# A change to a kernel

A Trainium2 kernel in Tile. Each change is traced through the code before it is run; then its result is given, and at the end why.

## The inputs

From the reference program:

~~~python
D_MODEL = 1024
BATCH = 1
SEQ = 2048
DEPTH = 1
DEC_BATCH = 8
DEC_SEQ = 1
PAST_LEN = 512
PAGE_SIZE = 128
D_MIX = D_MODEL
D_ATT = D_MIX // 2
D_CHK = D_MIX - D_ATT
HEAD_DIM = 64
N_HEADS = D_ATT // HEAD_DIM
CHUNK = 128
CH_GROUP = 128
N_GROUPS = D_CHK // CH_GROUP
Q_BLOCK = 128
EPS = 1e-6
SCALE = HEAD_DIM ** -0.5
SPLIT_IDX = (D_ATT, 2 * D_ATT, 3 * D_ATT, 3 * D_ATT + N_HEADS, 4 * D_ATT + N_HEADS,
             4 * D_ATT + N_HEADS + D_CHK, 4 * D_ATT + N_HEADS + 2 * D_CHK)
D_IN = 4 * D_ATT + N_HEADS + 3 * D_CHK
kernel_name = 'hymba_fox_chunk_gmlp_decode_step'
_drawn_inputs = setup_inputs
def setup_inputs(seed: int = 0) -> dict:
    key = jax.random.key(seed)
    ks = jax.random.split(key, 16)
    f32 = jnp.float32
    n_pages = PAST_LEN // PAGE_SIZE
    n_used = DEC_BATCH * n_pages
    n_phys = n_used + (n_used + 3) // 4
    nrm = jax.random.normal
    x_prompt = nrm(ks[0], (BATCH, SEQ, D_MODEL), f32)
    x_sample = nrm(ks[1], (DEC_BATCH, DEC_SEQ, D_MODEL), f32)
    cache_k = nrm(ks[2], (DEPTH, n_phys, PAGE_SIZE, N_HEADS, HEAD_DIM), f32)
    cache_v = nrm(ks[3], (DEPTH, n_phys, PAGE_SIZE, N_HEADS, HEAD_DIM), f32)
    cache_logf = jax.nn.log_sigmoid(3.0 + nrm(ks[4], (DEPTH, n_phys, PAGE_SIZE, N_HEADS), f32))
    page_table = jax.random.permutation(ks[5], n_phys)[:n_used].reshape(DEC_BATCH, n_pages).astype(jnp.int32)
    g_norm = 1.0 + 0.02 * nrm(ks[6], (DEPTH, D_MODEL), f32)
    w_in = nrm(ks[7], (DEPTH, D_MODEL, D_IN), f32) * D_MODEL ** -0.5
    b_f = 3.0 + 0.5 * nrm(ks[8], (DEPTH, N_HEADS), f32)
    g_q = 1.0 + 0.02 * nrm(ks[9], (DEPTH, HEAD_DIM), f32)
    g_k = 1.0 + 0.02 * nrm(ks[10], (DEPTH, HEAD_DIM), f32)
    g_v = 1.0 + 0.02 * nrm(ks[11], (DEPTH, D_CHK), f32)
    w_s = nrm(ks[12], (DEPTH, N_GROUPS, CHUNK, CHUNK), f32) * CHUNK ** -0.5
    b_s = 1.0 + 0.1 * nrm(ks[13], (DEPTH, N_GROUPS, CHUNK), f32)
    w_out = nrm(ks[14], (DEPTH, D_MIX, D_MODEL), f32) * D_MIX ** -0.5
    return {'x_prompt': x_prompt, 'x_sample': x_sample, 'cache_k': cache_k, 'cache_v': cache_v,
            'cache_logf': cache_logf, 'page_table': page_table, 'g_norm': g_norm, 'w_in': w_in,
            'b_f': b_f, 'g_q': g_q, 'g_k': g_k, 'g_v': g_v, 'w_s': w_s, 'b_s': b_s, 'w_out': w_out}
def setup_inputs(seed=0):
    import zlib
    import numpy as np
    out = dict(_drawn_inputs(seed))
    spreads = {}
    factors = {'cache_logf': 3.08, 'g_norm': 2.721, 'g_q': 25.047, 'g_v': 7.463}
    for name, (base, spread) in spreads.items():
        noise = np.random.default_rng([zlib.crc32(name.encode()), seed]).standard_normal(out[name].shape)
        drawn = base * np.exp(spread * noise) if base else spread * noise
        out[name] = __import__('jax').numpy.asarray(drawn.astype(out[name].dtype))
    for name, factor in factors.items():
        out[name] = (out[name] * factor).astype(out[name].dtype)
    return out
~~~

## The kernel

This version passes the check below. Parts that the changes do not touch are left out, as marked.

~~~python
from contextlib import ExitStack
from itertools import chain
import concourse.bass as bass
import concourse.tile as tile
from concourse import bass_utils, mybir
from concourse.masks import make_identity
from concourse._compat import with_exitstack
F32 = mybir.dt.float32
F32R = mybir.dt.float32r
BF16 = mybir.dt.bfloat16
I32 = mybir.dt.int32
AF = mybir.ActivationFunctionType
ALU = mybir.AluOpType
AX = mybir.AxisListType
PSUM = bass.MemoryType.PSUM
DRAM = bass.MemoryType.DRAM
P = 128
SEQ = 2048
D = 1024
KT = D // P
NT = SEQ // P
NH = 8
HD = 64
NG = 4
EPS = 1e-6
SCALE = HD ** -0.5
BIG = 1e30
DB = 8
NPG = 4
D_IN = 3592
OQ, OK, OV, OF = 0, 512, 1024, 1536
OZA, OU, OGV, OZC = 1544, 2056, 2568, 3080
NCP = 2
FILL = 0.41
FILL7 = 0.42
LAG = 6400.0
AVB = 4
NPAIR = 3
WK = 10
FGAP = 1500.0
NSC = 2
NTP = 3
NAV = 2
KB0 = (0, 4, 12, 24)
QCS = (0, 1, 2, 3)
DSUM = 4
AHEAD = 0.6
QLEAD = 3
PRE = 1.2
DEC = (3300, 10000, 8000, 28000)
DSTART = 2
OAHEAD = 2
KORDER = (4, 5, 6, 7, 0, 1, 2, 3)
WOENG = ('act',)
OFIRST = 1
PAIRS = (14,)
KSTART = 8
PACE = 800.0
SSTART = 10000.0
NBET = 2
GLAG = 2500.0
RLAG = 2800.0
LAG2 = [0.0] * 14 + [1500.0, 6000.0]
TLAG = 1300.0
TLAG0 = 1300.0
ACLAG = 5000.0
@with_exitstack
def hymba_step(ctx, tc, x_prompt, x_sample, cache_k, cache_v, cache_logf, page_table, g_norm, w_in,
# ... lines 69 to 84 left out
    lfs_out = logf_sample[0].rearrange("b s h -> (b s) h")
    gvs_out = gv_sample[0].rearrange("b s g c -> (b s) (g c)")
    ck = cache_k[0].rearrange("n p h d -> n p (h d)")
    cv = cache_v[0].rearrange("n p h d -> n p (h d)")
    clf = cache_logf[0]
    const = ctx.enter_context(tc.tile_pool(name="const", bufs=1))
    big = ctx.enter_context(tc.tile_pool(name="big", bufs=16))
    med = ctx.enter_context(tc.tile_pool(name="med", bufs=11))
    wk = ctx.enter_context(tc.tile_pool(name="wk", bufs=WK))
    sm = ctx.enter_context(tc.tile_pool(name="sm", bufs=12))
    dr = ctx.enter_context(tc.tile_pool(name="dr", bufs=1, space=DRAM))
    cnt = [0]
    def tname(t):
        cnt[0] += 1
        return f"{t}_{cnt[0]}"
    def s8(dt=F32, t="s8"):
        return big.tile([P, 2048], dt, tag="s8", name=tname(t))
    def s4(dt=F32, t="s4"):
        return med.tile([P, D], dt, tag="s4", name=tname(t))
    def raw2():
        return med.tile([P, 512], F32, tag="raw", bufs=3, name=tname("raw"))
    def s2(dt=F32, t="s2"):
        return wk.tile([P, 512], dt, tag="t2", name=tname(t))
    def small(n):
        return sm.tile([P, 8], F32, tag="sm", name=tname("sm"))[:, :n]
    pool_of = {}
    def bank(tag, n=512):
        pool, bufs = pool_of[tag]
        return pool.tile([P, n], F32, tag=tag, bufs=bufs, name=tname(tag))
    class Pe:
        clock = 0.0
        waiting = []
        given = 0
        decode, side, steps = 1e12, 1e12, None
    def pe(ns):
        Pe.clock += ns
    def later(ns, fn):
        Pe.given += 1
        Pe.waiting.append((Pe.clock + ns, Pe.given, fn))
        Pe.waiting.sort(key=lambda w_: w_[:2])
    def pump(all_=False):
        while Pe.waiting and (all_ or Pe.waiting[0][0] <= Pe.clock):
            Pe.waiting.pop(0)[2]()
        if not all_ and Pe.clock >= Pe.side:
            m = next(mgen)
            mdone[0] += m
            Pe.side = Pe.clock + PACE if mdone[0] < AHEAD * MT else 1e12
        if not all_ and Pe.clock >= Pe.decode:
            Pe.decode = Pe.clock + (next(Pe.steps, None) or 1e12)
    def mm(out, lhsT, rhs, start, stop, ns):
        nc.tensor.matmul(out, lhsT, rhs, start=start, stop=stop)
        pe(ns)
    def transpose(out, in_, idn):
        nc.tensor.transpose(out, in_, idn)
        pe(109)
    ctx.enter_context(tc.manual_schedule(engines={mybir.EngineType.PE}))
    zero1 = const.tile([P, 1], F32, name="zero1")
    nc.vector.memset(zero1, 0.0)
    nc.scalar.activation(sm.tile([P, 8], F32, tag="sm", name="junk0")[:, :1], zero1, AF.Square, bias=zero1)
    ident = const.tile([P, P], F32, name="ident")
    make_identity(nc, ident)
    identb = const.tile([P, P], BF16, name="identb")
# ... lines 147 to 151 left out
    maskb = const.tile([P, 2, P], BF16, name="maskb")
# ... lines 153 to 158 left out
    mhalf = const.tile([P, 8], F32, name="mhalf")
    nc.gpsimd.memset(mhalf, -0.5)
    pt_sb = const.tile([1, DB * NPG], I32, name="pt_sb")
    gT = const.tile([P, KT], F32, name="gT")
    nc.scalar.dma_start(gT, g_norm[0].rearrange("(k p) -> p k", p=P), allow_slow_non_contiguous=True)
    gqk = const.tile([P, 2, HD], F32, name="gqk")
    bfb = const.tile([P, NH], F32, name="bfb")
    gvT = const.tile([P, NG], F32, name="gvT")
    bsb = const.tile([P, NG, P], F32, name="bsb")
    w00 = const.tile([DB, NG], F32, name="w00")
    fz_all = const.tile([P, NT, NH], F32, name="fz_all")
    last = const.tile([NH, 4], F32, name="last")
    kbias = const.tile([P, NH, 40], F32, name="kbias")
    qref = const.tile([P, NH, 4], F32, name="qref")
    wst = s4(F32R, "wst").rearrange("s (g t) -> s g t", g=NG)
    hTs = const.tile([P, KT, 40], F32R, name="hTs")
    qk_hi = dr.tile([2 * 512, SEQ], F32, name="qk_hi")
    qk_lo = dr.tile([2 * 512, SEQ], F32, name="qk_lo")
    v_st = dr.tile([SEQ, 512], F32, name="v_st")
    mixT = dr.tile([512, SEQ], F32, name="mixT")
    mT = dr.tile([512, SEQ], F32, name="mT")
    zT = dr.tile([512, SEQ], F32, name="zT")
    aT = dr.tile([512, SEQ], F32, name="aT")
    cT = dr.tile([NH, SEQ], F32, name="cT")
    rT = dr.tile([NH, SEQ], F32, name="rT")
    p_s = dr.tile([DB, D_IN], F32, name="p_s")
    q_s = dr.tile([DB, 512], F32, name="q_s")
    kept = dr.tile([P, 512], F32, name="kept")
    ones_d = dr.tile([2, SEQ], F32, name="ones_d")
    mrow = dr.tile([NH, 2, SEQ], F32, name="mrow")
    lastd = dr.tile([NH, 4], F32, name="lastd")
    tiny = dr.tile([3, DB, NH], F32, name="tiny")
    def rstd_of(ss, n, rows, inv_n):
        r = small(n)[:rows]
        nc.gpsimd.tensor_scalar(r, ss, inv_n, EPS, op0=ALU.mult, op1=ALU.add)
        nc.gpsimd.tensor_tensor(r, r, mhalf[:rows, :n], op=ALU.pow)
        return r
    def split(hi, lo, src, eng):
        if eng == "act":
            nc.scalar.copy(hi, src)
        elif eng == "dve":
            nc.vector.tensor_copy(hi, src)
        else:
            nc.gpsimd.tensor_scalar(hi, src, 1.0, 0.0, op0=ALU.mult, op1=ALU.add)
        nc.vector.tensor_tensor(lo, src, hi.bitcast(F32), op=ALU.subtract)
    def split_weights(hi, lo, src, g, eng):
        if eng == "act":
            nc.scalar.activation(hi, src, AF.Copy, scale=g)
        else:
            nc.gpsimd.tensor_scalar(hi, src, g, 0.0, op0=ALU.mult, op1=ALU.add)
        nc.vector.scalar_tensor_tensor(lo, src, g, hi.bitcast(F32), op0=ALU.mult, op1=ALU.subtract)
    def log_sigmoid(out, z, rows, n, take):
        a, b, c, e = (take(n)[:rows] for _ in range(4))
        nc.vector.tensor_scalar(a, z, -1.0, None, op0=ALU.mult)
        nc.vector.tensor_tensor(a, a, z, op=ALU.min)
        nc.scalar.activation(e, a, AF.Exp, bias=zero1[:rows])
        yield
        nc.vector.tensor_scalar(b, e, 2.0, None, op0=ALU.add)
        nc.vector.reciprocal(b, b)
        yield
        nc.vector.tensor_tensor(b, b, e, op=ALU.mult)
        nc.vector.tensor_tensor(a, b, b, op=ALU.mult)
        yield
        nc.vector.tensor_scalar(c, a, 1.0 / 17.0, None, op0=ALU.mult)
        nc.vector.tensor_scalar(b, b, 2.0, None, op0=ALU.mult)
        for k in range(15, 1, -2):
            nc.vector.scalar_tensor_tensor(c, c, 1.0 / k, a, op0=ALU.add, op1=ALU.mult)
            if k % 4 == 1:
                yield
        nc.vector.scalar_tensor_tensor(c, c, 1.0, b, op0=ALU.add, op1=ALU.mult)
        yield
        nc.vector.scalar_tensor_tensor(out, z, 0.0, c, op0=ALU.min, op1=ALU.subtract)
    def load_unit(segs, raws=None, between=None):
        n = sum(m for _, m in segs)
        out = []
# ... lines 234 to 247 left out
    def norm_tile(xa, xv, rows=P):
        nc.sync.dma_start(xv, xa)
        junk = wk.tile([P, D], BF16, tag="t2", name=tname("junk"))[:rows]
        ss = small(1)[:rows]
        nc.scalar.activation(junk, xv, AF.Square, bias=zero1[:rows], accum_out=ss)
        r = rstd_of(ss, 1, rows, 1.0 / D)
        nc.vector.tensor_scalar(xv, xv, r, None, op0=ALU.mult)
        return xv
    xpair = {}
    def norm_prompt(i):
        if i < NT - 4:
            if i % 2 == 0:
                xpair[i // 2] = s8(t="xp")
            xv = xpair[i // 2][:, (i % 2) * D:(i % 2 + 1) * D]
        else:
            xv = s4(t="xt")
        return norm_tile(x[i * P:(i + 1) * P], xv)
# ... lines 265 to 278 left out
    def turn_sample(hv):
        pt = bank("tp")
        for k in range(KT):
            transpose(pt[:, k * DB:(k + 1) * DB], hv[:, k * P:(k + 1) * P], ident[:DB, :DB])
        p3 = pt[:, :KT * DB].rearrange("p (k t) -> p k t", k=KT)
        nc.vector.memset(hTs.bitcast(F32), 0.0)
        split(hTs[:, :, 0:DB], hTs[:, :, 32:32 + DB], p3, "act")
    def together(*gens):
        gens = list(gens)
        while gens:
            for g in list(gens):
                if next(g, None) is None:
                    gens.remove(g)
                else:
                    pump()
    def tok_products(unit, n, i):
        t = slice((i % 4) * P, (i % 4 + 1) * P)
        po = bank("acc")
        for k in range(KT):
            wh, wl = unit[k]
            hi, lo = (a[:, k % 4, t] for a in hT[i // 4][k // 4])
            mm(po[:, :n], hi, wh, k == 0, False, n * 0.422)
            mm(po[:, :n], hi, wl, False, False, n * 0.422)
            mm(po[:, :n], lo, wh, False, k == KT - 1, n * 0.422)
            yield 1
        return po
# ... lines 305 to 314 left out
        c0 = 0
# ... lines 316 to 318 left out
    def norm_factors(src, n, width, rows=P):
        sq = s2(t="sq")[:rows, :n * width]
        nc.scalar.activation(sq, src, AF.Square, bias=zero1[:rows])
        ss = small(n)[:rows]
        nc.vector.tensor_reduce(ss, sq.rearrange("p (n d) -> p n d", n=n), axis=AX.X, op=ALU.add)
        return rstd_of(ss, n, rows, 1.0 / width)
    def scaled(src, r, n, width, rows=P):
        o = s2(t="nrm")[:rows]
        ov = o[:, :n * width].rearrange("p (n d) -> p n d", n=n)
        nc.vector.tensor_tensor(ov, src.rearrange("p (n d) -> p n d", n=n),
                                r.unsqueeze(2).to_broadcast([rows, n, width]), op=ALU.mult)
        return o, ov
    def mul_g(ov, a, b, gap, width, rows=P):
        nc.vector.tensor_tensor(ov[:, a:b], ov[:, a:b], gap.unsqueeze(1).to_broadcast([rows, b - a, width]),
                                op=ALU.mult)
    def qkv_tile(u, unit, i):
# ... lines 335 to 341 left out
        if m:
            r = norm_factors(po[:, :m * HD], m, HD)
            cols = m * HD
            f0 = hs[0] * HD
            def scale():
                o, ov = scaled(po[:, :m * HD], r, m, HD)
                if nq:
# ... lines 349 to 353 left out
                def turn():
                    pt = bank("tp")
                    for j in range(m // 2):
                        transpose(pt[:, j * P:(j + 1) * P], o[:, j * P:(j + 1) * P], ident)
                    hi, lo = s2(F32R, "qkh")[:, :cols], s2(F32R, "qkl")[:, :cols]
                    split(hi, lo, pt[:, :cols], "act")
                    for src, dst in ((hi, qk_hi), (lo, qk_lo)):
                        nc.sync.dma_start(dst[f0:f0 + cols, t0:t0 + P].rearrange("(j p) t -> p j t", p=P),
                                          src.rearrange("p (j t) -> p j t", t=P).bitcast(F32))
# ... lines 363 to 373 left out
    def gv_tile(unit, i):
        po = yield from tok_products(unit, 512, i)
        r = norm_factors(po, NG, P)
        hi, lo = s2(F32R, "gvh"), s2(F32R, "gvl")
        def scale():
            o, _ = scaled(po, r, NG, P)
            split(hi, lo, o, "act")
# ... lines 381 to 398 left out
    def feat_steps(po, unit, f0, cp):
        for k in range(KT):
            wh, wl = unit[k]
            a, b = wh[:, f0:f0 + P], wl[:, f0:f0 + P]
            hi, lo = (t[:, k % 4] for t in hT[cp][k // 4])
            mm(po, a, hi, k == 0, False, 216)
            mm(po, a, lo, False, False, 216)
            mm(po, b, hi, False, k == KT - 1, 216)
            yield 648
    def twice_silu(po):
        th, sz = s2(t="th"), s2(t="sz")
        nc.scalar.activation(th, po, AF.Tanh, bias=zero1, scale=0.5)
        nc.vector.scalar_tensor_tensor(sz, th, 1.0, po, op0=ALU.add, op1=ALU.mult)
        return sz
    def cols_of(t, f, cp):
        return t[f * P:(f + 1) * P, cp * 512:(cp + 1) * 512]
    def u_steps(unit, f0, f, cp, tag, mx):
        nc.sync.dma_start(mx, cols_of(mixT, f, cp))
        po = bank(tag)
        yield from feat_steps(po, unit, f0, cp)
        nc.vector.scalar_tensor_tensor(mx, mx, 0.5, po, op0=ALU.mult, op1=ALU.mult)
    def zc_steps(unit, f0, f, cp, tag, mx):
        po = bank(tag)
        yield from feat_steps(po, unit, f0, cp)
        sz = twice_silu(po)
        nc.gpsimd.tensor_tensor(mx, mx, sz, op=ALU.mult)
        nc.sync.dma_start(cols_of(mT, f, cp), mx)
    def za_steps(unit, f0, f, cp, tag):
        po = bank(tag)
        yield from feat_steps(po, unit, f0, cp)
        nc.sync.dma_start(cols_of(zT, f, cp), twice_silu(po))
    def gates():
        css = []
        on = s2(t="on")[:8]
        nc.vector.memset(on, 1.0)
        nc.sync.dma_start(ones_d.rearrange("r (n t) -> (r n) t", n=4), on)
        ones8 = s2(t="ones8")[:NH]
        nc.vector.memset(ones8, 1.0)
        lf = s2(t="lf")[:, :NT * NH]
        lf3 = lf.rearrange("p (n h) -> p n h", h=NH)
        steps = log_sigmoid(lf, fz_all.rearrange("p n h -> p (n h)"), P, NT * NH, lambda n: s2(t="lsig")[:, :n])
        def step():
            if next(steps, 1) is None:
                later(GLAG, step)
            else:
                nc.sync.dma_start(lf_out.rearrange("(n p) h -> p n h", p=P), lf3, allow_slow_non_contiguous=True)
                later(3000, turn)
        def turn():
            for b in range(4):
                pt = bank("tp")
                for j in range(4):
                    transpose(pt[:NH, j * P:(j + 1) * P], lf3[:, 4 * b + j], ident)
                lT, cs = s2(t="lT")[:NH], s2(t="cs")[:NH]
                nc.scalar.copy(lT, pt[:NH])
                nc.vector.tensor_tensor_scan(cs, ones8, lT, 0.0 if b == 0 else last[:, b - 1:b],
                                             op0=ALU.mult, op1=ALU.add)
                nc.vector.tensor_copy(last[:, b:b + 1], cs[:, 511:512])
                nc.sync.dma_start(cT[:, b * 512:(b + 1) * 512], cs)
                css.append(cs)
            later(8000, turn_back)
        def turn_back():
            nc.sync.dma_start(lastd, last)
            nc.vector.memset(qref, 0.0)
            nc.sync.dma_start(qref[:, :, 1:4], lastd[:, 0:3].partition_broadcast(P),
                              allow_slow_non_contiguous=True)
            pt = bank("tp")
            for n in range(NT):
                transpose(pt[:, n * NH:(n + 1) * NH], css[n // 4][:, (n % 4) * P:(n % 4 + 1) * P], ident[:NH, :NH])
            cK = pt[:, :NT * NH].rearrange("p (n h) -> p h n", h=NH)
            for c in range(4):
                o, n = KB0[c], 4 * c + 4
                nc.vector.tensor_tensor(kbias[:, :, o:o + n], qref[:, :, c:c + 1].to_broadcast([P, NH, n]),
                                        cK[:, :, :n], op=ALU.subtract)
        later(GLAG, step)
    B = DB
    BH = DB * NH
    am_s = dr.tile([B, D], F32, name="am_s")
    z_s = dr.tile([B, 512], F32, name="z_s")
    o_s = dr.tile([B, NPG, NH * 576], F32, name="o_s")
    def silu2(z):
        th = s2(t="th")[:B]
        nc.scalar.activation(th, z, AF.Tanh, bias=zero1[:B], scale=0.5)
        nc.vector.scalar_tensor_tensor(th, th, 1.0, z, op0=ALU.add, op1=ALU.mult)
        return th
    def from_ps(o, n=512):
        t = s2(t="ps")[:B, :n]
        nc.sync.dma_start(t, p_s[:, o:o + n])
        return t
    def decode_gate():
        gvp = from_ps(OGV)
        gvn, _ = scaled(gvp, norm_factors(gvp, NG, P, rows=B), NG, P, rows=B)
        gvb = s2(t="gvb")[:B]
        nc.sync.dma_start(gvb, g_v[0].partition_broadcast(B))
        nc.vector.tensor_tensor(gvn, gvn, gvb, op=ALU.mult)
        nc.sync.dma_start(gvs_out, gvn)
        m2 = s2(t="m2")[:B]
        m3 = m2.rearrange("p (g c) -> p g c", g=NG)
        nc.vector.tensor_tensor(m3, gvn.rearrange("p (g c) -> p g c", g=NG),
                                w00.unsqueeze(2).to_broadcast([B, NG, P]), op=ALU.mult)
        nc.vector.tensor_tensor(m3, m3, bsb[:B, :, 0:1].to_broadcast([B, NG, P]), op=ALU.add)
        nc.vector.scalar_tensor_tensor(m2, m2, 0.5, from_ps(OU), op0=ALU.mult, op1=ALU.mult)
        nc.vector.tensor_tensor(m2, m2, silu2(from_ps(OZC)), op=ALU.mult)
        nc.sync.dma_start(am_s[:, 512:], m2)
        nc.sync.dma_start(z_s, silu2(from_ps(OZA)))
# ... lines 503 to 533 left out
    def page_loads(b, gs, jobs):
        prev = dmas.pop(0)
        for g in gs:
            at = pt_sb[0:1, b * NPG + g:b * NPG + g + 1]
            with (tc.issue_after(prev.ins) if prev is not None else ExitStack()):
                reg = nc.sync.value_load(at, min_val=0, max_val=n_phys - 1)
            for src, dst in jobs:
                ins = nc.sync.dma_start(dst(g), src[bass.ds(reg, 1)].rearrange("o p f -> (o p) f"))
        dmas.append(ins)
    def gates_and_scores(t):
        return (t[:, i * NPG * BH:(i + 1) * NPG * BH].rearrange("p (n m) -> p n m", n=NPG) for i in range(2))
    def decode_scores():
        keep = s2(t="keep")
        lfp, sc = gates_and_scores(keep)
        for b in range(B):
            hs = slice(b * NH, (b + 1) * NH)
            qb = s2(t="qb")
            nc.sync.dma_start(qb, q_s[b].partition_broadcast(P))
            for g in range(NPG):
                kb = s2(t="kb")
                page_loads(b, (g,), [(ck, lambda g: kb), (clf, lambda g: lfp[:, g, hs])])
                nc.gpsimd.tensor_tensor(kb, kb, qb, op=ALU.mult)
                nc.vector.tensor_reduce(sc[:, g, hs], kb.rearrange("p (n d) -> p n d", n=NH), axis=AX.X, op=ALU.add)
                yield DEC[0]
        nc.sync.dma_start(kept, keep)
    def decode_attention():
        keep = s8(t="keep")
        nc.sync.dma_start(keep[:, :512], kept)
        lfp, sc = gates_and_scores(keep)
        prT = keep[:, 512:896].rearrange("p (n m) -> p n m", n=NPG)
        nc.vector.memset(prT[:, :, BH:], 0.0)
        yield 5000
        one, lfT, cc = (s2(t=t)[:BH] for t in ("one", "lfT", "cc"))
        nc.vector.memset(one, 1.0)
        pt = bank("tp")
        for g in range(NPG):
            transpose(pt[:BH, g * P:(g + 1) * P], lfp[:, g], ident)
        nc.scalar.copy(lfT, pt[:BH])
        nc.vector.tensor_tensor_scan(cc, one, lfT, 0.0, op0=ALU.mult, op1=ALU.add)
        pt = bank("tp")
        for g in range(NPG):
            transpose(pt[:BH, g * P:(g + 1) * P], sc[:, g], ident)
        lg = s2(t="lg")[:BH]
        nc.vector.tensor_tensor(lg, cc, pt[:BH], op=ALU.add)
        own = small(8)[:BH]
        nc.sync.dma_start(own[:, 0:1], tiny[0].rearrange("b (h o) -> (b h) o", o=1))
        nc.sync.dma_start(own[:, 1:2], tiny[1].rearrange("b (h o) -> (b h) o", o=1))
        nc.vector.tensor_tensor(own[:, 0:1], own[:, 0:1], own[:, 1:2], op=ALU.add)
        nc.vector.tensor_tensor(own[:, 0:1], own[:, 0:1], cc[:, 511:512], op=ALU.add)
        nc.vector.tensor_reduce(own[:, 2:3], lg, axis=AX.X, op=ALU.min)
        nc.vector.tensor_tensor(own[:, 2:3], own[:, 2:3], own[:, 0:1], op=ALU.min)
        nc.scalar.activation(lg, lg, AF.Exp, bias=own[:, 2:3], scale=-1.0, accum_out=own[:, 3:4])
        nc.scalar.activation(own[:, 4:5], own[:, 0:1], AF.Exp, bias=own[:, 2:3], scale=-1.0)
        nc.vector.tensor_tensor(own[:, 5:6], own[:, 3:4], own[:, 4:5], op=ALU.add)
        nc.vector.reciprocal(own[:, 6:7], own[:, 5:6])
        nc.vector.tensor_scalar(lg, lg, own[:, 6:7], None, op0=ALU.mult)
        nc.vector.tensor_tensor(own[:, 7:8], own[:, 4:5], own[:, 6:7], op=ALU.mult)
        nc.sync.dma_start(tiny[2].rearrange("b (h o) -> (b h) o", o=1), own[:, 7:8])
        yield DEC[1]
        pt = bank("tp")
        for g in range(NPG):
            transpose(pt[:, g * BH:(g + 1) * BH], lg[:, g * P:(g + 1) * P], ident[:BH, :BH])
        nc.scalar.copy(prT[:, :, :BH], pt[:, :NPG * BH].rearrange("p (n m) -> p n m", n=NPG))
        for b in range(B):
            hs = slice(b * NH, (b + 1) * NH)
            vb = s8(t="vb").rearrange("p (g f) -> p g f", g=NPG)
            page_loads(b, range(NPG), [(cv, lambda g: vb[:, g])])
            def summed(b=b, vb=vb):
                po = bank("tp")
                for g in range(NPG):
                    mm(po[g * 32:(g + 1) * 32], prT[:, g, b * NH:b * NH + 32], vb[:, g], True, True, 216)
                t = s2(t="ob")
                nc.scalar.copy(t, po)
                for g in range(NPG):
                    nc.sync.dma_start(o_s[b, g, :NH * 512].rearrange("(n f) -> n f", n=NH), t[g * 32:g * 32 + NH])
            later(DEC[3], summed)
            yield DEC[2]
    def decode_out():
        am = s4(t="am")[:B]
        a2 = am[:, :512]
        nc.sync.dma_start(am[:, 512:], am_s[:, 512:])
        prs = small(NH)[:B]
        nc.sync.dma_start(prs, tiny[2])
        nc.vector.tensor_tensor(a2.rearrange("p (n d) -> p n d", n=NH),
# ... lines 618 to 628 left out
        pt = bank("tp")
# ... lines 630 to 650 left out
    def fill_weights(o):
        hi, lo = (s4(F32R, t).rearrange("p (k f) -> p k f", k=KT) for t in ("fh", "fl"))
        for half in range(2):
            raw = raw2().rearrange("p (k f) -> p k f", k=4)
            nc.sync.dma_start(raw, w[half * 512:(half + 1) * 512, o:o + P].rearrange("(k p) f -> p k f", p=P))
            for k in range(4):
                kk = 4 * half + k
                nc.gpsimd.tensor_scalar(raw[:, k], raw[:, k], gT[:, kk:kk + 1], 0.0, op0=ALU.mult, op1=ALU.add)
            sl = slice(4 * half, 4 * half + 4)
            nc.gpsimd.tensor_scalar(hi[:, sl], raw, 1.0, 0.0, op0=ALU.mult, op1=ALU.add)
            nc.gpsimd.tensor_tensor(lo[:, sl], raw, hi[:, sl].bitcast(F32), op=ALU.subtract)
        return [(hi[:, k], lo[:, k]) for k in range(KT)]
    def filler():
# ... lines 664 to 683 left out
        for cp in range(NCP, 4):
            mx = s2(t="mxu")
            yield from u_steps(units[0], 0, f, cp, "fl", mx)
            yield 0
            yield from zc_steps(units[1], 0, f, cp, "fl", mx)
            if cp == 3:
                break
            yield 0
            while "k2" not in heads.get(NH - 1, {}):
                yield -1
            load_out_weights(0)
    def fillers():
        yield from filler()
        load_out_weights(1)
        yield from out_tiles()
    fgen = fillers()
    debt, hold = [0.0], [0.0]
    def fill(ns):
        debt[0] += ns
        while debt[0] > 0 and Pe.clock >= hold[0]:
            got = next(fgen, None)
            if got is None or got < 0:
                debt[0] = 0.0
                return
            if got == 0:
                hold[0] = Pe.clock + FGAP
            debt[0] -= got
    def load_keys(h):
        k1, nb = s8(F32R, "k1"), s8(t="nb")
        b = 512 + h * HD
        nc.sync.dma_start(k1[:HD].bitcast(F32), qk_hi[b:b + HD])
        nc.sync.dma_start(k1[HD:].bitcast(F32), qk_lo[b:b + HD])
        nc.sync.dma_start(nb, cT[h].partition_broadcast(P))
        return dict(h=h, k1=k1, nb=nb)
    def load_values(hd):
        k2 = s8(F32R, "k2")
        h = hd["h"]
        b = 512 + h * HD
        nc.sync.dma_start(k2[:HD].bitcast(F32), qk_hi[b:b + HD])
        nc.sync.dma_start(k2[HD:HD + 2].bitcast(F32), ones_d)
        if h % 2 == 0:
            vst = s8(t="vst").rearrange("p (n e) -> p n e", e=P)
            nc.sync.dma_start(vst, v_st[:, h * HD:(h + 2) * HD].rearrange("(n p) e -> p n e", p=P))
            hd["vp"] = vst
        else:
            hd["vp"] = heads[h - 1]["vp"]
        hd.update(k2=k2, vst=hd["vp"][:, :, (h % 2) * HD:(h % 2 + 1) * HD])
    def pieces(nk):
        n = (nk + 511) // 512
        if nk % n == 0 and (nk // n) % 2 == 0 and nk // n >= 256:
            return [(a * (nk // n), nk // n) for a in range(n)]
        return [(a * 512, min(512, nk - a * 512)) for a in range(n)]
    def load_queries(h, c):
        while (h, c) not in shifted:
            if next(mgen, None) is None:
                pump(all_=True)
        t = s4(F32R, "q2")
        a, cs = h * HD, slice(c * 512, (c + 1) * 512)
        nc.sync.dma_start(t[:HD, :512].bitcast(F32), qk_hi[a:a + HD, cs])
        nc.sync.dma_start(t[HD:, :512].bitcast(F32), qk_hi[a:a + HD, cs])
        nc.sync.dma_start(t[:HD, 512:].bitcast(F32), qk_lo[a:a + HD, cs])
        nc.sync.dma_start(t[HD:HD + 2, 512:].bitcast(F32), mrow[h, :, cs])
        return t
    def load_hi(h, c):
        t = s4(F32R, "q1")
        a, cs = h * HD, slice(c * 1024, (c + 1) * 1024)
        nc.sync.dma_start(t[:HD].bitcast(F32), qk_hi[a:a + HD, cs])
        nc.sync.dma_start(t[HD:].bitcast(F32), qk_hi[a:a + HD, cs])
        return t
    def maxima(hd):
        h = hd["h"]
        mn = sm.tile([P, NT], F32, tag="mn", bufs=2, name=tname("mn"))
        nxt = load_hi(h, 0)
        for c in range(2):
            q = nxt
            if c == 0:
                nxt = load_hi(h, 1)
            for i in range(8 * c, 8 * c + 8):
                part = small(4)
                cut = pieces((i + 1) * P)
                for n, (c0, m) in enumerate(cut):
                    sp = bank("tp")[:, :m]
                    end = n == len(cut) - 1
                    mm(sp, q[:, (i % 8) * P:(i % 8 + 1) * P], hd["k1"][:, c0:c0 + m], True, not end, max(m, 256) * 0.422)
                    if end:
                        mm(sp[:, m - P:], identb, maskb[:, 0], False, True, 56)
                    nc.vector.tensor_tensor_reduce(out=sp, in0=sp, in1=hd["nb"][:, c0:c0 + m], scale=1.0,
                                                   scalar=(3.0e38 if n == 0 else part[:, n - 1:n]),
                                                   op0=ALU.add, op1=ALU.min,
                                                   accum_out=mn[:, i:i + 1] if end else part[:, n:n + 1])
                    yield m * 0.422
                if i % 4 == 3:
                    shifts(h, i // 4, mn)
    shifted = set()
    def shifts(h, c, mn):
        mx = sm.tile([P, 2, 4], F32R, tag="mx", bufs=2, name=tname("mx"))
        m4 = mn[:, 4 * c:4 * c + 4]
        md = small(4)
        nc.vector.tensor_scalar(md, m4, -1.0, qref[:, h, c:c + 1], op0=ALU.mult, op1=ALU.add)
        nc.vector.tensor_copy(mx[:, 0], md)
        nc.vector.tensor_tensor(mx[:, 1], md, mx[:, 0].bitcast(F32), op=ALU.subtract)
        def turn():
            shifted.add((h, c))
            pt = bank("tp")
            transpose(pt[:8, :P], mx.rearrange("p r n -> p (r n)").bitcast(F32), ident)
            t = s2(t="mt")[:8, :P]
            nc.scalar.copy(t, pt[:8, :P])
            for r in range(2):
                nc.sync.dma_start(mrow[h, r, c * 512:(c + 1) * 512].rearrange("(n p) -> n p", p=P), t[4 * r:4 * r + 4])
        later(1500, turn)
    avq = []
    def run_av(keep):
        while len(avq) > keep:
            avq.pop(0)()
    due = {}
    nt = [0]
    qload = {}
    def flush(slot, fn=None):
        if slot in due and fn in (None, due[slot]):
            due.pop(slot)()
    def values(hd):
        h = hd["h"]
        for at, c in enumerate(QCS):
            q = qload.pop((h, c))
            acc = accs[at % 2]
            st = {}
            for kt in range(4 * c + 4):
                if kt == 4 * c + 4 - QLEAD:
                    to = (h, QCS[at + 1]) if at < 3 else (h + 1, QCS[0])
                    if to[0] < NH:
                        qload[to] = load_queries(*to)
                n0 = max(0, kt - 4 * c) * P
                ns = max(512 - n0, 256) * 0.422
                sp = bank("sc")
                ks = slice(kt * P, (kt + 1) * P)
                mm(sp[:, n0:], hd["k1"][:, ks], q[:, n0:512], True, False, ns)
                if kt >= 4 * c:
                    mm(sp[:, n0:n0 + P], identb, maskb[:, 1], False, False, 56)
                mm(sp[:, n0:], hd["k2"][:HD + 2, ks], q[:HD + 2, 512 + n0:], False, True, ns)
                if kt == 0:
                    flush(at % 2)
                p = ring[nt[0] % len(ring)]
                nt[0] += 1
                nc.scalar.activation(p[:, n0:], sp[:, n0:], AF.Exp, bias=kbias[:, h, KB0[c] + kt:KB0[c] + kt + 1], scale=-1.0)
                if kt == 0:
                    p0 = p
                elif kt == 1:
                    if n0:
                        nc.gpsimd.memset(p[:, :n0], 0.0)
                        n0 = 0
                    nc.gpsimd.tensor_tensor(acc, p0, p, op=ALU.add)
                else:
                    eng = nc.vector if kt % DSUM == DSUM - 1 else nc.gpsimd
                    eng.tensor_tensor(acc[:, n0:], acc[:, n0:], p[:, n0:], op=ALU.add)
                def step(kt=kt, p=p, n0=n0, acc=acc, c=c, st=st, at=at):
                    if kt == 0:
                        st["av"] = bank("av")
                    av, fin = st["av"], kt == 4 * c + 3
                    e = kt % 2
                    mm(av[e * HD:(e + 1) * HD, n0:], hd["vst"][:, kt], p[:, n0:], kt < 2, kt >= 4 * c + 2,
                       (512 - n0) * 0.844)
                    if fin:
                        t = s2(t="at")
# ... lines 847 to 849 left out
                        def add_up():
                            pt = bank("tp")
                            for j in range(4):
                                transpose(pt[:, j * P:(j + 1) * P], acc[:, j * P:(j + 1) * P], ident)
                            rs = small(4)
                            nc.vector.tensor_reduce(rs, pt.rearrange("p (j k) -> p j k", j=4), axis=AX.X, op=ALU.add)
                            nc.vector.reciprocal(rs, rs)
                            def done():
                                pt = bank("tp")
                                transpose(pt[:4, :P], rs, ident)
                                t = s2(t="rt")[:4, :P]
                                nc.scalar.copy(t, pt[:4, :P])
                                nc.sync.dma_start(rT[h, c * 512:(c + 1) * 512].rearrange("(n p) -> n p", p=P), t)
                                if h == NH - 1:
                                    finished[0] += 1
                                    for i in range(OFIRST if finished[0] == 1 else 0):
                                        prepare(i)
                            later(2000, done)
                        due[at % 2] = add_up
                        later(ACLAG, lambda: flush(at % 2, add_up))
                avq.append(step)
                c0 = Pe.clock
                if kt % AVB == AVB - 1:
                    run_av(AVB)
                yield 2 * ns + Pe.clock - c0
    MT = 17408 * 0.422
    VT = 17408 * 0.422 * 4
    heads = {}
    def all_maxima():
        for h in range(NH):
            yield from maxima(heads[h])
            if h + 1 < NH:
                load_values(heads[h + 1])
    wo_hl = {}
    def load_out_weights(f):
        for n, k in enumerate(KORDER):
            if n % 2 == 0:
                t = s8(F32R, "wo")
            hi, lo = (t[:, (2 * (n % 2) + r) * 512:(2 * (n % 2) + r + 1) * 512] for r in range(2))
            raw = raw2()
            nc.sync.dma_start(raw, wo[k * P:(k + 1) * P, f * 512:(f + 1) * 512])
            split(hi, lo, raw, WOENG[n % len(WOENG)])
            wo_hl[k, f] = hi, lo
    def rows_of(t, t0):
        return t[:, t0:t0 + P].rearrange("(k p) t -> p k t", p=P)
# ... lines 895 to 898 left out
        m4, r4 = (s2(t=t).rearrange("p (k t) -> p k t", k=4) for t in ("m4", "r4"))
# ... lines 900 to 912 left out
    def out_products(i, hi, lo, tags):
        xy = s4(t="xy")
        nc.sync.dma_start(xy, x[i * P:(i + 1) * P])
        for f in range(2):
# ... lines 917 to 925 left out
            if i == NT - 1:
                nc.scalar.dma_start(y[i * P:(i + 1) * P, fs], xy[:, fs])
        if i < NT - 1:
            nc.scalar.dma_start(y[i * P:(i + 1) * P], xy)
    finished = [0]
    ins = {}
    def prepare(i):
        if i < NT and i not in ins and finished[0] > i // 4:
            ins[i] = out_inputs(i)
    last_phase = [False]
    def out_tiles():
        am = gs = None
        for i in range(NT):
            prepare(i)
            while i not in ins :
                yield -1
                prepare(i)
            for n in range(1, OAHEAD + 1):
                prepare(i + n)
            if i == DSTART:
                Pe.decode, Pe.steps = Pe.clock, decode_attention()
                decode_gate()
            if i == 13:
                for _ in Pe.steps:
                    pass
                pump(all_=True)
                am = decode_out()
            if i == 14:
# ... lines 954 to 956 left out
            if i == 14:
                next(gs, None)
    mgen = all_maxima()
    mdone = [0.0]
    SEGS = [[(0, 384)], [(384, 384)], [(768, 384)], [(1152, 392)],
            [(OGV, 512)], [(OU, 256), (OZC, 256)], [(OU + 256, 256), (OZC + 256, 256)], [(OZA, 512)]]
    WID = [sum(m for _, m in s) for s in SEGS]
    order = [3, 0, 1, 2, 4, 5, 6, 7]
    with ExitStack() as p1:
        psa = p1.enter_context(tc.tile_pool(name="psa", bufs=2, space=PSUM, reuse_waits="tile"))
        pool_of.update(acc=(psa, 4), tp=(psa, 2), pm=(psa, 2))
# ... lines 968 to 987 left out
        def mix_weights():
            wsp = bank("tp")
            for g in range(NG):
                transpose(wsp[:, g * P:(g + 1) * P], wsr[:, g * P:(g + 1) * P], ident)
            wsp3 = wsp.rearrange("s (g t) -> s g t", g=NG)
            split(wst[:, :, :P], wst[:, :, P:], wsp3, "act")
# ... lines 994 to 1045 left out
    psb = ctx.enter_context(tc.tile_pool(name="psb", bufs=1, space=PSUM, reuse_waits="tile"))
    pool_of.update(sc=(psb, NSC), tp=(psb, NTP), av=(psb, NAV), fl=(psb, 1))
    ring = []
    for t in [s8(t="p")] + [s4(t="p") for _ in range(NPAIR)]:
        ring += [t[:, a:a + 512] for a in range(0, t.shape[1], 512)]
    accs = [s2(t="acc") for _ in range(2)]
    Pe.side = 1e12
    while mdone[0] < AHEAD * MT:
        c = next(mgen)
        mdone[0] += c
        fill(c * PRE)
        pump()
    qload[0, QCS[0]] = load_queries(0, QCS[0])
    for h in range(NH):
        if h + 1 < NH:
            heads[h + 1] = load_keys(h + 1)
        vdone = 0.0
        for c in values(heads[h]):
            vdone += c
            fill(c * (FILL if h < NH - 1 else FILL7))
            pump()
            while mdone[0] / MT < min(h + vdone / VT + AHEAD, NH):
                m = next(mgen, None)
                if m is None:
                    mdone[0] = NH * MT
                    break
                mdone[0] += m
                fill(m * (FILL if h < NH - 1 else FILL7))
                pump()
    run_av(0)
    pump(all_=True)
    hold[0] = 0.0
    last_phase[0] = True
    for _ in fgen:
        pump()
_INS = ['x_prompt', 'x_sample', 'cache_k', 'cache_v', 'cache_logf', 'page_table', 'g_norm', 'w_in',
        'b_f', 'g_q', 'g_k', 'g_v', 'w_s', 'b_s', 'w_out']
_OUTS = [((1, 2048, 1024), 'float32'), ((8, 1, 1024), 'float32'), ((1, 1, 2048, 8, 64), 'float32'),
         ((1, 1, 2048, 8, 64), 'float32'), ((1, 1, 2048, 8), 'float32'), ((1, 8, 1, 8, 64), 'float32'),
         ((1, 8, 1, 8, 64), 'float32'), ((1, 8, 1, 8), 'float32'), ((1, 8, 1, 4, 128), 'float32')]
def kernel(**inputs):
# ... lines 1087 to 1093 left out
    for name in _INS:
        a = _np.ascontiguousarray(inputs[name])
        arrays[f"in_{name}_dram"] = a
        args.append(nc.dram_tensor(f"in_{name}_dram", a.shape, _mybir.dt.from_np(a.dtype), kind="ExternalInput").ap())
    for i, (shape, dtype) in enumerate(_OUTS):
        dt = _mybir.dt.from_np(_np.dtype(dtype))
        args.append(nc.dram_tensor(f"out_{i}_dram", shape, dt, kind="ExternalOutput").ap())
# ... lines 1101 to 1105 left out
~~~

## The check

Each version is built for the chip and then run in the instruction-level simulator with its race detector on. The run must end, and the outputs must be finite and agree with the reference within bounds. A version can fail by a data race, a semaphore race, a deadlock, NaN or inf, wrong values, a read of memory that it has not written, or a refusal by the build. The simulator fills memory that was never written with NaN and refuses most reads of bytes that still belong to an earlier tile. Tile gives a tile its slot at its first write; tiles of one tag take their slots in the order in which the code first writes them, while other ready work may be reordered; a deadlock over slots is found when the kernel is built. The race detector takes semaphore waits and drains, with what follows from them, as order. Queue order serves between TensorE's matmuls and transposes, except in the row-tile case below; on another engine it does not order a compute instruction's write after an earlier compute instruction's read, whatever the distance. It also counts as data races, when nothing orders them, two engines on one PSUM bank and 32-partition quadrant, reads included; two matmuls from different row tiles of one tiling mode into one bank and quadrant; and two Pool instructions in which different Q7 cores both read or both write the same 16 partitions, the cores being counted from each operand's start partition. A wait on an engine's compute instruction covers its earlier compute instructions. Most reads of SBUF or PSUM bytes last written under another tensor's name are refused, padding included.

## Change 1, to the kernel above

~~~diff
--- before.py
+++ after.py
@@ -34,21 +34,20 @@
 FILL = 0.41
 FILL7 = 0.42
 LAG = 6400.0
-AVB = 4
+AVB = 8
 NPAIR = 3
 WK = 10
 FGAP = 1500.0
 NSC = 2
 NTP = 3
 NAV = 2
-KB0 = (0, 4, 12, 24)
 QCS = (0, 1, 2, 3)
 DSUM = 4
 AHEAD = 0.6
 QLEAD = 3
 PRE = 1.2
-DEC = (3300, 10000, 8000, 28000)
-DSTART = 2
+DEC = (3300, 15000, 26000, 14000)
+DSTART = 3
 OAHEAD = 2
 KORDER = (4, 5, 6, 7, 0, 1, 2, 3)
 WOENG = ('act',)
@@ -56,6 +55,7 @@
 PAIRS = (14,)
 KSTART = 8
 PACE = 800.0
+NBIG = {"s8": 14, "vb": 2}
 SSTART = 10000.0
 NBET = 2
 GLAG = 2500.0
@@ -88,7 +88,7 @@
     cv = cache_v[0].rearrange("n p h d -> n p (h d)")
     clf = cache_logf[0]
     const = ctx.enter_context(tc.tile_pool(name="const", bufs=1))
-    big = ctx.enter_context(tc.tile_pool(name="big", bufs=16))
+    big = ctx.enter_context(tc.tile_pool(name="big", bufs=1))
     med = ctx.enter_context(tc.tile_pool(name="med", bufs=11))
     wk = ctx.enter_context(tc.tile_pool(name="wk", bufs=WK))
     sm = ctx.enter_context(tc.tile_pool(name="sm", bufs=12))
@@ -97,8 +97,8 @@
     def tname(t):
         cnt[0] += 1
         return f"{t}_{cnt[0]}"
-    def s8(dt=F32, t="s8"):
-        return big.tile([P, 2048], dt, tag="s8", name=tname(t))
+    def s8(dt=F32, t="s8", tag="s8"):
+        return big.tile([P, 2048], dt, tag=tag, bufs=NBIG[tag], name=tname(t))
     def s4(dt=F32, t="s4"):
         return med.tile([P, D], dt, tag="s4", name=tname(t))
     def raw2():
@@ -168,8 +168,6 @@
     w00 = const.tile([DB, NG], F32, name="w00")
     fz_all = const.tile([P, NT, NH], F32, name="fz_all")
     last = const.tile([NH, 4], F32, name="last")
-    kbias = const.tile([P, NH, 40], F32, name="kbias")
-    qref = const.tile([P, NH, 4], F32, name="qref")
     wst = s4(F32R, "wst").rearrange("s (g t) -> s g t", g=NG)
     hTs = const.tile([P, KT, 40], F32R, name="hTs")
     qk_hi = dr.tile([2 * 512, SEQ], F32, name="qk_hi")
@@ -179,14 +177,12 @@
     mT = dr.tile([512, SEQ], F32, name="mT")
     zT = dr.tile([512, SEQ], F32, name="zT")
     aT = dr.tile([512, SEQ], F32, name="aT")
-    cT = dr.tile([NH, SEQ], F32, name="cT")
+    kx = dr.tile([NH, 4, SEQ], F32, name="kx")
     rT = dr.tile([NH, SEQ], F32, name="rT")
     p_s = dr.tile([DB, D_IN], F32, name="p_s")
     q_s = dr.tile([DB, 512], F32, name="q_s")
     kept = dr.tile([P, 512], F32, name="kept")
-    ones_d = dr.tile([2, SEQ], F32, name="ones_d")
     mrow = dr.tile([NH, 2, SEQ], F32, name="mrow")
-    lastd = dr.tile([NH, 4], F32, name="lastd")
     tiny = dr.tile([3, DB, NH], F32, name="tiny")
     def rstd_of(ss, n, rows, inv_n):
         r = small(n)[:rows]
@@ -428,12 +424,11 @@
         yield from feat_steps(po, unit, f0, cp)
         nc.sync.dma_start(cols_of(zT, f, cp), twice_silu(po))
     def gates():
-        css = []
-        on = s2(t="on")[:8]
-        nc.vector.memset(on, 1.0)
-        nc.sync.dma_start(ones_d.rearrange("r (n t) -> (r n) t", n=4), on)
         ones8 = s2(t="ones8")[:NH]
         nc.vector.memset(ones8, 1.0)
+        for r in range(2, 4):
+            for b in range(4):
+                nc.sync.dma_start(kx[:, r, b * 512:(b + 1) * 512], ones8)
         lf = s2(t="lf")[:, :NT * NH]
         lf3 = lf.rearrange("p (n h) -> p n h", h=NH)
         steps = log_sigmoid(lf, fz_all.rearrange("p n h -> p (n h)"), P, NT * NH, lambda n: s2(t="lsig")[:, :n])
@@ -453,22 +448,10 @@
                 nc.vector.tensor_tensor_scan(cs, ones8, lT, 0.0 if b == 0 else last[:, b - 1:b],
                                              op0=ALU.mult, op1=ALU.add)
                 nc.vector.tensor_copy(last[:, b:b + 1], cs[:, 511:512])
-                nc.sync.dma_start(cT[:, b * 512:(b + 1) * 512], cs)
-                css.append(cs)
-            later(8000, turn_back)
-        def turn_back():
-            nc.sync.dma_start(lastd, last)
-            nc.vector.memset(qref, 0.0)
-            nc.sync.dma_start(qref[:, :, 1:4], lastd[:, 0:3].partition_broadcast(P),
-                              allow_slow_non_contiguous=True)
-            pt = bank("tp")
-            for n in range(NT):
-                transpose(pt[:, n * NH:(n + 1) * NH], css[n // 4][:, (n % 4) * P:(n % 4 + 1) * P], ident[:NH, :NH])
-            cK = pt[:, :NT * NH].rearrange("p (n h) -> p h n", h=NH)
-            for c in range(4):
-                o, n = KB0[c], 4 * c + 4
-                nc.vector.tensor_tensor(kbias[:, :, o:o + n], qref[:, :, c:c + 1].to_broadcast([P, NH, n]),
-                                        cK[:, :, :n], op=ALU.subtract)
+                ch, cl = s2(F32R, "ch")[:NH], s2(F32R, "cl")[:NH]
+                split(ch, cl, cs, "act")
+                for r, t in enumerate((ch, cl)):
+                    nc.sync.dma_start(kx[:, r, b * 512:(b + 1) * 512], t.bitcast(F32))
         later(GLAG, step)
     B = DB
     BH = DB * NH
@@ -557,7 +540,7 @@
                 yield DEC[0]
         nc.sync.dma_start(kept, keep)
     def decode_attention():
-        keep = s8(t="keep")
+        keep = s8(t="keep", tag="vb")
         nc.sync.dma_start(keep[:, :512], kept)
         lfp, sc = gates_and_scores(keep)
         prT = keep[:, 512:896].rearrange("p (n m) -> p n m", n=NPG)
@@ -596,7 +579,7 @@
         nc.scalar.copy(prT[:, :, :BH], pt[:, :NPG * BH].rearrange("p (n m) -> p n m", n=NPG))
         for b in range(B):
             hs = slice(b * NH, (b + 1) * NH)
-            vb = s8(t="vb").rearrange("p (g f) -> p g f", g=NPG)
+            vb = s8(t="vb", tag="vb").rearrange("p (g f) -> p g f", g=NPG)
             page_loads(b, range(NPG), [(cv, lambda g: vb[:, g])])
             def summed(b=b, vb=vb):
                 po = bank("tp")
@@ -689,7 +672,7 @@
             if cp == 3:
                 break
             yield 0
-            while "k2" not in heads.get(NH - 1, {}):
+            while "k1" not in heads.get(NH - 1, {}):
                 yield -1
             load_out_weights(0)
     def fillers():
@@ -709,25 +692,24 @@
                 hold[0] = Pe.clock + FGAP
             debt[0] -= got
     def load_keys(h):
-        k1, nb = s8(F32R, "k1"), s8(t="nb")
+        k2 = s8(F32R, "k2")
+        b = 512 + h * HD
+        nc.sync.dma_start(k2[:HD].bitcast(F32), qk_hi[b:b + HD])
+        nc.sync.dma_start(k2[HD:HD + 4].bitcast(F32), kx[h])
+        return dict(h=h, k2=k2)
+    def load_values(hd):
+        k1 = s8(F32R, "k1")
+        h = hd["h"]
         b = 512 + h * HD
         nc.sync.dma_start(k1[:HD].bitcast(F32), qk_hi[b:b + HD])
         nc.sync.dma_start(k1[HD:].bitcast(F32), qk_lo[b:b + HD])
-        nc.sync.dma_start(nb, cT[h].partition_broadcast(P))
-        return dict(h=h, k1=k1, nb=nb)
-    def load_values(hd):
-        k2 = s8(F32R, "k2")
-        h = hd["h"]
-        b = 512 + h * HD
-        nc.sync.dma_start(k2[:HD].bitcast(F32), qk_hi[b:b + HD])
-        nc.sync.dma_start(k2[HD:HD + 2].bitcast(F32), ones_d)
         if h % 2 == 0:
             vst = s8(t="vst").rearrange("p (n e) -> p n e", e=P)
             nc.sync.dma_start(vst, v_st[:, h * HD:(h + 2) * HD].rearrange("(n p) e -> p n e", p=P))
             hd["vp"] = vst
         else:
             hd["vp"] = heads[h - 1]["vp"]
-        hd.update(k2=k2, vst=hd["vp"][:, :, (h % 2) * HD:(h % 2 + 1) * HD])
+        hd.update(k1=k1, vst=hd["vp"][:, :, (h % 2) * HD:(h % 2 + 1) * HD])
     def pieces(nk):
         n = (nk + 511) // 512
         if nk % n == 0 and (nk // n) % 2 == 0 and nk // n >= 256:
@@ -742,46 +724,47 @@
         nc.sync.dma_start(t[:HD, :512].bitcast(F32), qk_hi[a:a + HD, cs])
         nc.sync.dma_start(t[HD:, :512].bitcast(F32), qk_hi[a:a + HD, cs])
         nc.sync.dma_start(t[:HD, 512:].bitcast(F32), qk_lo[a:a + HD, cs])
-        nc.sync.dma_start(t[HD:HD + 2, 512:].bitcast(F32), mrow[h, :, cs])
+        nc.sync.dma_start(t[HD:HD + 2, 512:].bitcast(F32), kx[h, 2:4, cs])
+        nc.sync.dma_start(t[HD + 2:HD + 4, 512:].bitcast(F32), mrow[h, :, cs])
         return t
     def load_hi(h, c):
         t = s4(F32R, "q1")
         a, cs = h * HD, slice(c * 1024, (c + 1) * 1024)
         nc.sync.dma_start(t[:HD].bitcast(F32), qk_hi[a:a + HD, cs])
-        nc.sync.dma_start(t[HD:].bitcast(F32), qk_hi[a:a + HD, cs])
+        nc.sync.dma_start(t[HD:HD + 2].bitcast(F32), kx[h, 2:4, cs])
         return t
     def maxima(hd):
         h = hd["h"]
-        mn = sm.tile([P, NT], F32, tag="mn", bufs=2, name=tname("mn"))
         nxt = load_hi(h, 0)
         for c in range(2):
             q = nxt
             if c == 0:
                 nxt = load_hi(h, 1)
             for i in range(8 * c, 8 * c + 8):
-                part = small(4)
                 cut = pieces((i + 1) * P)
+                if i % 4 == 0:
+                    part = sm.tile([P, 4, len(cut)], F32, tag="mn", bufs=3, name=tname("mn"))
                 for n, (c0, m) in enumerate(cut):
                     sp = bank("tp")[:, :m]
                     end = n == len(cut) - 1
-                    mm(sp, q[:, (i % 8) * P:(i % 8 + 1) * P], hd["k1"][:, c0:c0 + m], True, not end, max(m, 256) * 0.422)
+                    mm(sp, q[:HD + 2, (i % 8) * P:(i % 8 + 1) * P], hd["k2"][:HD + 2, c0:c0 + m], True, not end,
+                       max(m, 256) * 0.422)
                     if end:
                         mm(sp[:, m - P:], identb, maskb[:, 0], False, True, 56)
-                    nc.vector.tensor_tensor_reduce(out=sp, in0=sp, in1=hd["nb"][:, c0:c0 + m], scale=1.0,
-                                                   scalar=(3.0e38 if n == 0 else part[:, n - 1:n]),
-                                                   op0=ALU.add, op1=ALU.min,
-                                                   accum_out=mn[:, i:i + 1] if end else part[:, n:n + 1])
+                    nc.vector.tensor_reduce(part[:, i % 4, n:n + 1], sp, axis=AX.X, op=ALU.min)
                     yield m * 0.422
                 if i % 4 == 3:
-                    shifts(h, i // 4, mn)
+                    shifts(h, i // 4, part)
     shifted = set()
-    def shifts(h, c, mn):
+    def shifts(h, c, part):
         mx = sm.tile([P, 2, 4], F32R, tag="mx", bufs=2, name=tname("mx"))
-        m4 = mn[:, 4 * c:4 * c + 4]
-        md = small(4)
-        nc.vector.tensor_scalar(md, m4, -1.0, qref[:, h, c:c + 1], op0=ALU.mult, op1=ALU.add)
-        nc.vector.tensor_copy(mx[:, 0], md)
-        nc.vector.tensor_tensor(mx[:, 1], md, mx[:, 0].bitcast(F32), op=ALU.subtract)
+        if c:
+            m4 = small(4)
+            nc.vector.tensor_reduce(m4, part, axis=AX.X, op=ALU.min)
+        else:
+            m4 = part[:, :, 0]
+        nc.vector.tensor_scalar(mx[:, 0], m4, -1.0, None, op0=ALU.mult)
+        nc.vector.scalar_tensor_tensor(mx[:, 1], m4, -1.0, mx[:, 0].bitcast(F32), op0=ALU.mult, op1=ALU.subtract)
         def turn():
             shifted.add((h, c))
             pt = bank("tp")
@@ -819,12 +802,12 @@
                 mm(sp[:, n0:], hd["k1"][:, ks], q[:, n0:512], True, False, ns)
                 if kt >= 4 * c:
                     mm(sp[:, n0:n0 + P], identb, maskb[:, 1], False, False, 56)
-                mm(sp[:, n0:], hd["k2"][:HD + 2, ks], q[:HD + 2, 512 + n0:], False, True, ns)
+                mm(sp[:, n0:], hd["k2"][:HD + 4, ks], q[:HD + 4, 512 + n0:], False, True, ns)
                 if kt == 0:
                     flush(at % 2)
                 p = ring[nt[0] % len(ring)]
                 nt[0] += 1
-                nc.scalar.activation(p[:, n0:], sp[:, n0:], AF.Exp, bias=kbias[:, h, KB0[c] + kt:KB0[c] + kt + 1], scale=-1.0)
+                nc.scalar.activation(p[:, n0:], sp[:, n0:], AF.Exp, bias=zero1, scale=-1.0)
                 if kt == 0:
                     p0 = p
                 elif kt == 1:
@@ -868,10 +851,9 @@
                         due[at % 2] = add_up
                         later(ACLAG, lambda: flush(at % 2, add_up))
                 avq.append(step)
-                c0 = Pe.clock
-                if kt % AVB == AVB - 1:
-                    run_av(AVB)
-                yield 2 * ns + Pe.clock - c0
+                if kt % AVB == AVB - 1 or kt == 4 * c + 3:
+                    run_av(0)
+                yield 2 * ns + (512 - n0) * 0.844
     MT = 17408 * 0.422
     VT = 17408 * 0.422 * 4
     heads = {}
@@ -942,9 +924,6 @@
                 prepare(i)
             for n in range(1, OAHEAD + 1):
                 prepare(i + n)
-            if i == DSTART:
-                Pe.decode, Pe.steps = Pe.clock, decode_attention()
-                decode_gate()
             if i == 13:
                 for _ in Pe.steps:
                     pass
@@ -1060,6 +1039,10 @@
         if h + 1 < NH:
             heads[h + 1] = load_keys(h + 1)
         vdone = 0.0
+        if h == DSTART - 1:
+            decode_gate()
+        if h == DSTART:
+            Pe.decode, Pe.steps = Pe.clock, decode_attention()
         for c in values(heads[h]):
             vdone += c
             fill(c * (FILL if h < NH - 1 else FILL7))
~~~

### Trace

1. Diff in order.
- Constants: `AVB` 4→8, `KB0` removed, `DEC` and `DSTART` changed, `NBIG = {"s8": 14, "vb": 2}` added.
- Pool `big`: default bufs 16→1, and `s8()` now passes `bufs=NBIG[tag]`.
- `kbias`, `qref`, `ones_d` and `lastd` are removed. `cT` becomes `kx` [8,4,2048].
- `gates`: ones go to kx rows 2 and 3, ch/cl go to rows 0 and 1, and `turn_back` is gone.
- Decode: `keep` and `vb` move to tag vb.
- `filler` waits for "k1". `load_keys` loads k2 (68 rows). `load_values` loads k1 and vst.
- `load_queries` fills rows 64..67 and `load_hi` fills rows 64..65.
- `maxima`: 66-row matmul and a plain min reduce into `part`. `shifts` negates it without qref.
- `values`: k2[:68], bias zero1, and `run_av(0)` at group ends.
- Decode starts move to h == 2 and h == 3.

2. Algebra of the new shift. Previously the exponent was -(-qk + md) + qref - cK with md = qref - m, which equals qk + m - cK. Now k2 rows 64..67 are ch, cl, 1, 1, and q rows are 1, 1, mhi, mlo. So sp = -qk + cK - m, and exp(-sp) is the same quantity. Maxima now drops the q_hi·k_lo part, but every key of a query shares the same shift, so this cancels between numerator and row sum. The shift only has to keep exp in range, and a low-part error does that.

3. Shapes of `part`. `pieces((i+1)*P)` gives n = 1 for i = 0..3, 2 for 4..7 (i=4: 640 → 2×320), 3 for 8..11 and 4 for 12..15. The length taken at `i % 4 == 0` therefore holds for the whole group, and all 4·n entries are written before `shifts`. At c=0, `part[:, :, 0]` is [128,4], matching `mx[:, 0]`. `scalar_tensor_tensor` gives -m4 - hi, the right low part. The Vector reduce has one PSUM input, which is legal.

4. Unwritten rows. In q1, rows 66.. are unwritten, and the read is `q[:HD + 2]`. In k2, rows 0..67 are written, and reads take 66 or 68. In the second half of q2, rows 0..67 are written and `q[:HD + 4, 512 + n0:]` is read. kx rows 2,3 are written at the head of `gates` and rows 0,1 in `turn`, where cT was written. The first `load_keys(0)` call is on left-out lines, but it already needed cT from `turn`. No new unwritten read is visible.

5. Ring and `AVB`. The ring has 4 + 3·2 = 10 views. Pending steps reach 8 at kt = 7 and are emptied there. For c=0 they empty at kt 3, for c=2 at 7 and 11, for c=3 at 7 and 15. Eight is below ten, so no view is rewritten in the trace before its AV matmul is traced. The fin step sets `due[at % 2]`, which is flushed at kt==0 two chunks later, before `acc` is rewritten at kt==1.

6. Tag vb, two slots. `keep` holds one through prT until the last `summed`, so the vb tiles share the other. `summed(b)` is given 14000 later and the next load comes after 26000, so the release is traced first. Even if drained at i == 13, a load waits for no PE instruction that stands behind its own `summed`. No cycle here.

7. Tag s8, 14 slots, in phase 2. Live before the output weights are loaded: hT of cp 2 and 3, ring 1, k1/k2 of two heads, and vst of one or two pairs. If hT takes 4 tiles a group, that is 8+1+4+2 = 15 when `load_values(heads[2])` runs in mid values(1). The fifteenth, vst(2), waits for k1(1), whose last reads come earlier in PE order than values(2). This delays the load and closes no cycle.

8. Tag s8 in phase 1: how many tiles does hT need? `tok_products` reads `a[:, k % 4, t] for a in hT[i // 4][k // 4]`, with t up to 512. Each entry is [128, 4, 512] in 4-byte words = 8 KiB, exactly one `s8` tile. There are 4 token groups, 2 halves of k and hi/lo: 16 tiles. The allocation stands in left-out `turn_tile`, so its home is tested by space. Hi and lo of 1024×2048 fp32 values fill 128 KiB per partition. `med` is 11·4 + 3·2 = 50 KiB and `wk` 20 KiB, so only `big` can hold them. `norm_prompt` agrees: it uses `s8` only for `i < NT - 4` and turns to `s4` for the last four tiles, just when the fourth group would fill `big`. The low part is 4 bytes as well: matmuls pair it with the same weights as the F32R high part, and hTs keeps both in F32R.

9. Could groups be released early? `order = [3, 0, 1, 2, 4, 5, 6, 7]`: units 3, 0, 1, 2 and 4 are token units whose products run over i = 0..15. After them come feature units for cp 0 and 1, and `filler` reads hT[2] and hT[3] in phase 2. So hT[0] is last read well after hT[3] is first needed (i = 12..15 of the first unit). No interleave that frees a group before then fits, since one unit's weights alone take 32 KiB of the 44 KiB in `med`.

10. Machine trace. hT groups 0..2 take 12 slots and xp tiles come and go in the other two (this alone narrows the former four). Group 3 needs 4 more. Two are given, and the fifteenth first write waits for a release. Every occupied hT slot is released only after later matmuls. PE is under `manual_schedule`, so the matmuls of unit 3 on token tiles 12..15 stand before those later reads, and they need the group-3 tiles still waiting for a slot. The wait is circular. The two buffers moved to tag vb cannot serve tag s8. Left-out lines are unchanged and the old `s8()` had no tag argument, so none of their calls can ask for vb.

11. Remaining: `decode_gate` at h == 2 reads p_s, w00 and bsb. Their writers are on left-out lines, and the passing schedule read them later. `kept` comes from `decode_scores`, 32 steps of 3300, about 106 us, against several hundred us of clock before h == 3. The t2 tiles held long there (accs 2, mxu 2, cc/lg) stay under ten.

12. Weighing: the attention rewrite holds up. The slot split is the fault: 14 slots for 16 hT tiles that live together. It is met first and on every schedule, when slots are assigned at build. The forecast is a deadlock over tag s8. The residual doubt is the left-out allocation of hT.

Verdict before the run: it deadlocks (chance of passing: 12 in 100).

### Result

The version deadlocked.

~~~text
DeadlockException: Deadlock detected!
Tile raw_162_1019 (needed by I-1020, InstDMACopy from kernel.py::236) is waiting for a slot of tag 'raw' of pool 'med' (bufs=3); all of that tag's slots are held by raw_157_1005, raw_158_1009, raw_161_1015.
Tile hh_132_847 (needed by I-861, InstTensorCopy from kernel.py::194) is waiting for a slot of tag 's8' of pool 'big' (bufs=14); all of that tag's slots are held by hh_130_845, hh_14_154, hh_16_156, hh_60_404, hh_62_406, hh_95_630, hh_97_632, hl_131_846, hl_15_155, hl_17_157, hl_61_405, hl_63_407, hl_96_631, hl_98_633.
Tile wh_155_1003 (needed by I-1011, InstTensorScalarPtr from kernel.py::204) is waiting for a slot of tag 's4' of pool 'med' (bufs=11); all of that tag's slots are held by wh_10_143, wh_12_151, wh_20_177, wh_22_185, wl_11_144, wl_13_152, wl_21_178, wl_23_186, wst_3_110, xt_137_883, xt_145_936.
If the tiles on a line above must be live at the same time, raise bufs= for their tag or give some of them another tag.
  line 1084, in kernel: with _tile.TileContext(nc, schedule_with_timeline_sim=True) as tc:
~~~

## Trying a fix

Steps 8 to 10 found it: `hh_132_847` is hT tile 15; the 14 holders, `hh_14_154` to `hl_131_846`, fill `NBIG["s8"]`. The `raw` and `wh_155_1003` lines likely follow. The idle "vb" slots must carry two hT tiles; group 1's leave before `keep`, and 18 buffers would strain SBUF.

~~~diff
--- before.py
+++ after.py
@@ -98,5 +98,10 @@
         cnt[0] += 1
         return f"{t}_{cnt[0]}"
+    turned = [0]
     def s8(dt=F32, t="s8", tag="s8"):
+        if t in ("hh", "hl"):
+            turned[0] += 1
+            if turned[0] in (5, 6):
+                tag = "vb"
         return big.tile([P, 2048], dt, tag=tag, bufs=NBIG[tag], name=tname(t))
     def s4(dt=F32, t="s4"):
~~~

The fifth and sixth hT tiles, `hh_60` and `hl_61`, take both "vb" slots, leaving 14 for tag s8, and the total stays at 16 buffers of 8 KiB. Group 1 likely has its last reads before phase 2, so `keep` can follow. Risks are the tight 14 slots in phase 2, the tiles held by the early decode, and the new shift, none of which the first run reached; step 7's waits look free of a cycle. Chance of passing: 76 in 100.

The patched version passed the check.

The pass confirms that two more slots for the `hT` tiles close the deadlock, and that the build then finds no cycle over slots in phase 2; the patched version was not run on a chip. The patch cures the fault and keeps the whole change. It gives up the exclusive use of tag vb: `keep` can start only after `hh_60` or `hl_61` is released. The choice of the fifth and sixth tiles as group 1's rests on the order of calls in left-out lines.

## Why change 1 failed

The deciding rule comes from the check's text and the message: without `offset=`, tiles share slots only within their tag, and a cycle of waits over slots is refused when the kernel is built. Before the change the single tag had `bufs=16`, just enough for the `hT` tiles, and the decode tiles came only at out tile 2, long after the early groups were done with. The split kept the bytes and lost that sharing over time.

On a chip. The build stops while the instructions are being ordered, so no program exists and nothing reaches a chip.

The trace in hindsight. Steps 8 to 10 decided it, with "the fifteenth first write waits for a release", and the first message bears out the count. Its eight `wh`/`wl` tiles also agree with step 9's 32 KiB. Step 8 placed the `hT` tiles, whose allocation is on left-out lines, in pool `big` by a space argument, and the message bears it out by listing `hh` and `hl` tiles as the holders of tag 's8' of pool 'big'.

The first build stopped in phase 1. The patched version keeps two `vb` slots and 14 `s8` slots, and its pass agrees with the conclusions of steps 6 and 7 that no cycle closes there. It also keeps the rewritten maxima, the `kx` rows, `AVB`, `part` and the decode starts at h == 2 and h == 3, which supports steps 2 to 5 and settles the doubt of step 11 for the check.

To carry over. When a pool tag is split in two with the total kept, count the peak of tiles living together under the remaining tag in every phase, not only where the moved tiles are used. Here the indexing of `hT` gave 16 before any attention tile existed. A peak above the number of slots only delays a write where the slot is released without anything that stands behind that write, as in step 7; it deadlocks where the release itself waits for the write, as in step 10.
